# A change to a kernel

A Trainium2 kernel in raw Bass. Each change is traced through the code before it is run; then its result is given, and at the end why.

## The inputs

From the reference program:

~~~python
D_MODEL = 1024
BATCH = 1
SEQ = 256
DEPTH = 1
DEC_BATCH = 8
DEC_SEQ = 8
PAST_LEN = 2048
PAGE_SIZE = 128
MIX_WIDTH = D_MODEL
ATTN_WIDTH = MIX_WIDTH // 2
CONV_CH = MIX_WIDTH - ATTN_WIDTH
N_HEADS = 8
HEAD_DIM = ATTN_WIDTH // N_HEADS
MOBA_BLOCK = 256
MOBA_TOPK = 3
Q_CHUNK = 32
CONV_K = 31
GN_GROUPS = 8
D_FF = ((8 * D_MODEL // 3 + 255) // 256) * 256
DEEPNORM_ALPHA = (2.0 * DEPTH) ** 0.25
DEEPNORM_BETA = (8.0 * DEPTH) ** -0.25
LN_EPS = 1e-5
NEG_INF = -1e30
kernel_name = 'hymba_moba_conformer_macaron_decoder_step'
_drawn_inputs = setup_inputs
def setup_inputs(seed: int = 0) -> dict:
    key = jax.random.key(seed)
    ks = jax.random.split(key, 32)
    n_pages = PAST_LEN // PAGE_SIZE
    n_pool = (DEC_BATCH * n_pages * 5) // 4
    f32 = jnp.float32
    def nrm(k, shape, s):
        return jax.random.normal(k, shape, f32) * s
    w_in = nrm(ks[8], (DEPTH, D_MODEL, 3 * ATTN_WIDTH + 2 * CONV_CH), D_MODEL ** -0.5)
    w_in = w_in.at[:, :, 2 * ATTN_WIDTH:3 * ATTN_WIDTH].multiply(DEEPNORM_BETA)
    page_table = jax.random.permutation(ks[5], n_pool)[:DEC_BATCH * n_pages].reshape(DEC_BATCH, n_pages).astype(jnp.int32)
    return {
        'x_prompt': nrm(ks[0], (BATCH, SEQ, D_MODEL), 1.0),
        'x_sample': nrm(ks[1], (DEC_BATCH, DEC_SEQ, D_MODEL), 1.0),
        'cache_k': nrm(ks[2], (DEPTH, n_pool, N_HEADS, PAGE_SIZE, HEAD_DIM), 1.0),
        'cache_v': nrm(ks[3], (DEPTH, n_pool, N_HEADS, PAGE_SIZE, HEAD_DIM), 1.0),
        'state_conv': nrm(ks[4], (DEPTH, DEC_BATCH, CONV_K - 1, CONV_CH), 1.0),
        'page_table': page_table,
        'c_prompt': nrm(ks[6], (BATCH, D_MODEL), 1.0),
        'c_sample': nrm(ks[7], (DEC_BATCH, D_MODEL), 1.0),
        'w_ada': nrm(ks[9], (DEPTH, D_MODEL, 9 * D_MODEL), D_MODEL ** -0.5),
        'b_ada': nrm(ks[10], (DEPTH, 9 * D_MODEL), 0.02),
        'ffn1_wg': nrm(ks[11], (DEPTH, D_MODEL, D_FF), D_MODEL ** -0.5),
        'ffn1_wu': nrm(ks[12], (DEPTH, D_MODEL, D_FF), D_MODEL ** -0.5),
        'ffn1_wd': nrm(ks[13], (DEPTH, D_FF, D_MODEL), D_FF ** -0.5 * DEEPNORM_BETA),
        'w_in': w_in,
        'w_dw': nrm(ks[14], (DEPTH, CONV_K, CONV_CH), CONV_K ** -0.5),
        'b_dw': nrm(ks[15], (DEPTH, CONV_CH), 0.02),
        'gn_g': 1.0 + nrm(ks[16], (DEPTH, CONV_CH), 0.05),
        'gn_b': nrm(ks[17], (DEPTH, CONV_CH), 0.02),
        'beta_attn': 1.0 + nrm(ks[18], (DEPTH, ATTN_WIDTH), 0.05),
        'beta_conv': 1.0 + nrm(ks[19], (DEPTH, CONV_CH), 0.05),
        'w_out': nrm(ks[20], (DEPTH, MIX_WIDTH, D_MODEL), MIX_WIDTH ** -0.5 * DEEPNORM_BETA),
        'ffn2_wg': nrm(ks[21], (DEPTH, D_MODEL, D_FF), D_MODEL ** -0.5),
        'ffn2_wu': nrm(ks[22], (DEPTH, D_MODEL, D_FF), D_MODEL ** -0.5),
        'ffn2_wd': nrm(ks[23], (DEPTH, D_FF, D_MODEL), D_FF ** -0.5 * DEEPNORM_BETA),
        'ln_g': 1.0 + nrm(ks[24], (DEPTH, 3, D_MODEL), 0.05),
        'ln_b': nrm(ks[25], (DEPTH, 3, D_MODEL), 0.02),
    }
def setup_inputs(seed=0):
    import zlib
    import numpy as np
    out = dict(_drawn_inputs(seed))
    spreads = {}
    factors = {'b_dw': 8.0, 'gn_g': 7.606, 'gn_b': 22.089, 'beta_attn': 64.0, 'beta_conv': 8.0}
    for name, (base, spread) in spreads.items():
        noise = np.random.default_rng([zlib.crc32(name.encode()), seed]).standard_normal(out[name].shape)
        drawn = base * np.exp(spread * noise) if base else spread * noise
        out[name] = __import__('jax').numpy.asarray(drawn.astype(out[name].dtype))
    for name, factor in factors.items():
        out[name] = (out[name] * factor).astype(out[name].dtype)
    return out
~~~

## The kernel

This version passes the check below. Parts that the changes do not touch are left out, as marked.

~~~python
from contextlib import ExitStack
import numpy as np
import concourse.bass as bass
from concourse import mybir
F32 = mybir.dt.float32
F32R = mybir.dt.float32r
I32 = mybir.dt.int32
U32 = mybir.dt.uint32
ALU = mybir.AluOpType
ACT = mybir.ActivationFunctionType
AX = mybir.AxisListType.X
AXY = mybir.AxisListType.XY
P = 128
D = 1024
NCH = D // P
# ... lines 16 to 18 left out
T = SEQ + NS
# ... lines 20 to 33 left out
EPS = 1e-5
# ... lines 35 to 37 left out
UMAX = NCH * UC
CB = ST + SEQ + DB * (ST + DT)
SB = ST + DT
QG = 32
C_ID, C_SEL, C_LN, C_GN, C_REL = 0, P, P + 16, 2 * P + 16, 3 * P + 16
# ... lines 43 to 45 left out
C_RC = C_IOTA + 8
C_M = C_RC + 8
C_EPS = C_M + 1
C_SUM = C_EPS + 1
C_SWAP = C_SUM + P
# ... lines 51 to 57 stand in the diff
    c[:, C_ID:C_ID + P] = np.eye(P)
    c[:, C_LN:C_LN + P] = 1.0 / D
    c[:, C_GN:C_GN + P] = (p[:, None] // 64 == p[None, :] // 64) / 64.0
    for at, q0, keys in ((0, 0, P), (P, P, 2 * P)):
        rel = np.arange(keys)[None, :] - (q0 + p[:, None])
        c[:, C_REL + at:C_REL + at + keys] = np.where(rel <= 0, rel, -3e34)
    for r in range(9):
        c[r::QG, C_SEL + r] = 1.0
# ... lines 66 to 69 left out
    m = 2.0 ** (-(h + 1.0))
    key = np.arange(120) - 56
    ok = (key[None, :] >= 0) & (key[None, :] <= t[:, None]) & (r[:, None] == h[:, None] % 2)
    c[:, C_OWN:C_OWN + 120] = np.where(ok, m[:, None] * (key[None, :] - t[:, None]), NEG)
    c[:, C_IOTA:C_IOTA + 8] = np.arange(8)[None, :]
# ... lines 75 to 80 stand in the diff
        for r_ in range(2):
            at = C_TURN + QG * (2 * e + r_)
            c[:, at:at + QG] = ((h[:, None] == 2 * (col[None, :QG] // 8) + e) & (r[:, None] == r_) & (t[:, None] == col[None, :QG] % 8))
    c[:, C_GSUM:C_GSUM + 2] = (p[:, None] // 64 == np.arange(2)[None, :]) / 64.0
    c[:, C_GOUT:C_GOUT + P] = p[:, None] % QG == col[None, :] // 64
# ... lines 86 to 142 left out
def slot_before(phase, u):
    if phase[0] == WIN[0]:
        if u == 0:
            return -1
        return phase[0] + u - (2 if u == WIN[2] - 1 else 3)
    if phase[0] == WOUT[0]:
        return (WIN[0] + 9, WIN[0] + 8, WIN[0] + 6, WOUT[0])[u]
# ... lines 150 to 156 stand in the diff
        def sb(name, shape, dt=F32, stack=es):
            return stack.enter_context(nc.sbuf_tensor(name, shape, dt))
        def sem(name):
            return es.enter_context(nc.semaphore(name))
        bank = es.enter_context(nc.psum_tensor("bank", [P, 8, 512], F32))
        con = sb("con", [P, C_N])
        xT = sb("xT", [P, NCH, T])
        yT = sb("yT", [P, NCH, T])
        mh = sb("mh", [P, NCH, T], F32R)
        with ExitStack() as scope:
            s_even = sb("s_even", [P, NCH * T], F32, scope)
        ml = sb("ml", [P, NCH, T], F32R)
# ... lines 169 to 181 left out
        fold_g = sb("fold_g", [P, 2, NCH, 9])
        fold_b = sb("fold_b", [P, 2, NCH, 9])
        cT = sb("cT", [P, NCH, QG])
        pages = sb("pages", [1, DB * NPG], I32)
        tmp = sb("tmp", [P, 4, T])
# ... lines 187 to 194 left out
        with ExitStack() as scope:
            yrow = sb("yrow", [P, 3, D], F32, scope)
        with ExitStack() as scope:
# ... lines 198 to 202 left out
            qb = sb("qb", [P, DB, NH, QG], F32, scope)
            qo = sb("qo", [P, DB, NHP, QG], F32, scope)
# ... lines 205 to 230 left out
        csam = tmp[:, :, :].rearrange("p a t -> p (a t)")[0:NS, 2 * T:2 * T + CC]
# ... lines 232 to 241 left out
        def kT_view(k, half):
            return kT[:, k % 2, 1024 * half:1024 * half + 1024].rearrange("p (x n q) -> p x q n", x=4, q=2)
        def bank_keys(half):
            return bank[:, 2 * half:2 * half + 2, :].rearrange("p b (x q n) -> p (b x) q n", x=2, q=2)
        ident = con[:, C_ID:C_ID + P]
        lnones = con[:, C_LN:C_LN + P]
        gnones = con[:, C_GN:C_GN + P]
        ld_c, c_t, ld_ident = sem("ld_c"), sem("c_t"), sem("ld_ident")
        ld_con, ld_par, ld_x, ld_pages, ld_state = sem("ld_con"), sem("ld_par"), sem("ld_x"), sem("ld_pages"), sem("ld_state")
        raw_in = [sem(f"raw_in{k}") for k in range(RING)]
        kv_in = [sem(f"kv_in{k}") for k in range(KV_RING)]
        w_hi, w_lo, w_used, ada_used = sem("w_hi"), sem("w_lo"), sem("w_used"), sem("ada_used")
        ada_in = [sem("ada_in0"), sem("ada_in1")]
        wo_in = [sem("wo_in0"), sem("wo_in1")]
        par_t, x_t, c_zero, c_silu, par_ready, x_in = (sem(n) for n in ("par_t", "x_t", "c_zero", "c_silu", "par_ready", "x_in"))
        ada_row, ada_t, ada_out = (sem(n) for n in ("ada_row", "ada_t", "ada_out"))
        m_ready, mh_ready, ml_ready, ax_ready, y_ready = (sem(n) for n in ("m_ready", "mh_ready", "ml_ready", "ax_ready", "y_ready"))
# ... lines 259 to 265 stand in the diff
        h_ready = [sem("h_ready1"), sem("h_ready2")]
        hh_ready = [sem("hh_ready1"), sem("hh_ready2")]
        hl_ready = [sem("hl_ready1"), sem("hl_ready2")]
        n_ready = sem("n_ready")
        dve_step, act_step, pool_step = sem("dve_step"), sem("act_step"), sem("pool_step")
        win_mm, sig_ready, glu_ready, u_out = (sem(n) for n in ("win_mm", "sig_ready", "glu_ready", "u_out"))
        tok_t, tok_out, st_t, st_in, gl_t, gl_out = (sem(n) for n in ("tok_t", "tok_out", "st_t", "st_in", "gl_t", "gl_out"))
        pad_ready, conv_ready = sem("pad_ready"), sem("conv_ready")
        ps_mm, ps_ready, pmax_ready, pexp, pp_ready, pp_t, pp_out, pv_mm, pv_out = (
            sem(n) for n in ("ps_mm", "ps_ready", "pmax_ready", "pexp", "pp_ready", "pp_t", "pp_out", "pv_mm", "pv_out"))
        q_zero, q_ready = sem("q_zero"), sem("q_ready")
        gs_copy, gsum_ready, gate_mm, nmax_ready, swap_mm, rsum_mm, ri_ready = (
            sem(n) for n in ("gs_copy", "gsum_ready", "gate_mm", "nmax_ready", "swap_mm", "rsum_mm", "ri_ready"))
        kt_ready, kt_low, kt_high, k_used, s_evac, own_ready, eb_ready, ex_ready, pt_ready, pt_evac, v_used, av_evac = (
            sem(n) for n in ("kt_ready", "kt_low", "kt_high", "k_used", "s_evac", "own_ready", "eb_ready", "ex_ready",
                             "pt_ready", "pt_evac", "v_used", "av_evac"))
        acc_ready, acc_evac, at_mm = sem("acc_ready"), sem("acc_evac"), sem("at_mm")
        conv_prompt, conv_sample = sem("conv_prompt"), sem("conv_sample")
        gm_mm, gc_ready, gq_ready, gv_mm, gs_ready, gx_ready, gy_ready = (
            sem(n) for n in ("gm_mm", "gc_ready", "gq_ready", "gv_mm", "gs_ready", "gx_ready", "gy_ready"))
        gr_ready, ge_mm = sem("gr_ready"), sem("ge_mm")
        ysum_step = sem("ysum_step")
        fold_step, fold_ready = sem("fold_step"), sem("fold_ready")
        out_t, out_row, stored = sem("out_t"), sem("out_row"), sem("stored")
        stored_early, stored_conv = sem("stored_early"), sem("stored_conv")
# ... lines 291 to 305 left out
        def page_numbers(b, engine=mybir.EngineType.SP):
            _, page = nc.values_load_multi_w_load_instructions(
# ... lines 308 to 310 left out
        def load_pages(eng, cache, kvi, page, xs=range(4)):
            slot = kv_raw(kvi)
            for x in xs:
                src = i["cache_" + cache][0][bass.ds(page[2 * x], 1)]
                if cache == "k":
                    eng.dma_start(slot[:, 512 * x:512 * x + 512], src.rearrange("a h (g r) d -> (a h g) (r d)", r=8)).then_inc(kv_in[kv_slot(kvi)], 16)
                else:
                    eng.dma_start(slot[x:P:4, :].rearrange("p (h f) -> p h f", h=NH),
                                  src.rearrange("a h (g r) d -> g (a h) (r d)", r=4)).then_inc(kv_in[kv_slot(kvi)], 16)
        @block.sync
        def _(sp):
            sp.dma_start(con[:, 0:C_LN], i["consts"][:, 0:C_LN]).then_inc(ld_ident, 16)
            def slot_of(phase, u):
                return (phase[1] + u) % RING
            def load(phase, u, src, size, wait):
# ... lines 326 to 328 left out
                sp.dma_start(raw[:, k, 0:size].rearrange("p (k c) -> p k c", c=UC), src).then_inc(raw_in[k], 16)
# ... lines 330 to 365 left out
            sp.dma_start(con[:, C_LN:C_N], i["consts"][:, C_LN:C_N]).then_inc(ld_con, 16)
# ... lines 367 to 414 left out
            for u in range(2, WOUT[2]):
                load(WOUT, u, cols(i["w_out"], slice(UC * u, UC * u + UC)), NCH * UC, (v_used, 24 + u - 1))
# ... lines 417 to 419 left out
            for n in range(6):
                half, tt = n // 3, n % 3
                w = P if tt < 2 else NS
                c = slice(512 * half, 512 * half + 512)
                sp.wait_ge(out_row, n + 1)
                dst = o["y_prompt"][0, P * tt:P * tt + P, c] if tt < 2 else o["y_sample"].rearrange("b t f -> (b t) f")[:, c]
                sp.dma_start(dst, yrow[0:w, tt, c]).then_inc(stored, 16)
# ... lines 427 to 430 left out
        def _(pool):
            def y_sums(n):
                for q in range(1, 4):
# ... lines 434 to 436 left out
                    pool.tensor_tensor(tmp[:, 3, :], yT[:, 0, :] if q == 1 else tmp[:, 3, :], yT[:, q, :], ALU.add).then_inc(ysum_step, 1)
            def late_sum(n, q):
# ... lines 439 to 443 left out
                pool.tensor_tensor(tmp[:, 3, :], yT[:, 4, :] if q == 5 else tmp[:, 3, :], yT[:, q, :], ALU.add).then_inc(ysum_step, 1)
            def square_sum(n, q):
                pool.wait_ge(sq_ready, 8 * n + q + 1)
                if q > 1:
                    pool.wait_ge(sqsum_step, 6 * n + q - 1)
                pool.tensor_tensor(tmp[:, 2, :], tmp[:, 0, :] if q == 1 else tmp[:, 2, :], tmp[:, q % 2, :], ALU.add).then_inc(sqsum_step, 1)
            def norm(n):
                y_sums(n)
                for q in range(1, 5):
                    square_sum(n, q)
                late_sum(n, 5)
# ... lines 455 to 464 stand in the diff
            pool.dma_start(prow[0:72, 0, :], i["b_ada"].rearrange("o (r f) -> (o r) f", f=P)).then_inc(ld_par, 16)
            pool.dma_start(prow[72:96, 0, :], i["ln_g"].rearrange("o j (r f) -> (o j r) f", f=P)).then_inc(ld_par, 16)
            pool.dma_start(prow[96:120, 0, :], i["ln_b"].rearrange("o j (r f) -> (o j r) f", f=P)).then_inc(ld_par, 16)
            for n, name in enumerate(("b_dw", "gn_g", "gn_b", "beta_attn", "beta_conv")):
# ... lines 469 to 474 left out
            for n in range(2):
                pool.tensor_tensor(fold_g[:, n], sc[:, n], par1[:, 72 + 8 * n:80 + 8 * n].unsqueeze(2).to_broadcast([P, 8, 9]), ALU.mult)
                ins = pool.tensor_tensor(fold_b[:, n], sc[:, n], par1[:, 96 + 8 * n:104 + 8 * n].unsqueeze(2).to_broadcast([P, 8, 9]), ALU.mult)
# ... lines 478 to 482 left out
            pool.tensor_scalar(par1[:, 72:88], par1[:, 72:88], ALPHA, None, ALU.mult)
            pool.tensor_scalar(par1[:, 96:112], par1[:, 96:112], ALPHA, None, ALU.mult).then_inc(fold_ready, 1)
# ... lines 485 to 492 left out
            for c in range(1, NCC):
                pool.wait_ge(glu_ready, c + 1)
                acc_c = yT[:, NCC + c, :]
                sam = cbuf[:, c, ST + SEQ:CB].rearrange("p (b k) -> p b k", b=DB)
                for k in range(TAPS):
                    w = dwT[:, NCC * k + c:NCC * k + c + 1]
                    to = acc_c if k == 0 else tmp[:, k % 2, :]
                    more = (par2[:, c:c + 1], ALU.mult, ALU.add) if k == 0 else (None, ALU.mult)
# ... lines 501 to 512 left out
        def _(act):
            def hi(phase, u, size=NCH * UC, more=0):
# ... lines 515 to 528 left out
                act.copy(wh(slot_w(phase, u))[:, 0:size], landed(phase, u)[:, 0:size]).then_inc(w_hi, 1)
# ... lines 530 to 536 left out
            def ada_rows(a, a_, b=4):
# ... lines 538 to 540 left out
                act.copy(rows[:, a_ % 2, :], bank[:, b + a_ % 2, 0:UC]).then_inc(ada_row, 1)
            def split_m(u):
                for n in mod_chunks(u):
                    act.wait_ge(m_ready, n + 1)
                    act.copy(mh[:, n, :], yT[:, n, :]).then_inc(mh_ready, 1)
            for u in range(ADA0):
                ada_rows(u, u)
                if u == X_AT:
                    for n in range(6):
                        act.wait_ge(x_t, n + 1)
                        tt, half = n // 2, n % 2
                        w = P if tt < 2 else NS
                        act.copy(xT[:, 4 * half:4 * half + 4, P * tt:P * tt + w],
# ... lines 554 to 558 left out
            def up(ffn, phase, down):
                gr, sr, hr, hhr = g_ready[ffn], silu_ready[ffn], h_ready[ffn], hh_ready[ffn]
                def body(pair, pair_):
# ... lines 562 to 567 left out
                    for cc in range(2):
# ... lines 569 to 574 left out
                        act.activation(tmp[:, cc, :], bank[:, cc, 0:T], ACT.Silu).then_inc(sr, 1)
# ... lines 576 to 579 left out
                    for cc in range(2):
                        act.wait_ge(hr, 2 * pair + cc + 1)
                        act.copy(hh[:, bass.ds(2 * pair + cc, 1), :].rearrange("p a t -> p (a t)"), tmp[:, 2 + cc, :]).then_inc(hhr, 1)
# ... lines 583 to 585 left out
            def square(n, q):
# ... lines 587 to 592 left out
                act.activation(tmp[:, q % 2, :], yT[:, q, :], ACT.Square).then_inc(sq_ready, 1)
# ... lines 594 to 604 left out
                    if u == 9:
                        square(n, 4)
                        square(n, 5)
            def norm(n, first, meanwhile=lambda: None):
                act.wait_ge(ld_con, 16)
# ... lines 610 to 622 stand in the diff
                        act.wait_ge(m_ready, 8 * (1 + n) + q + 1)
                        act.copy(mh[:, q, :], uT[:, q, :]).then_inc(mh_ready, 1)
                    elif q % 2:
                        continue
                    act.wait_ge(xn_ready, 8 * n + q + 1)
                    act.activation(xT[:, q, :], yT[:, q, :], ACT.Identity, scale=par1[:, 72 + 8 * n + q:73 + 8 * n + q],
                                   bias=par1[:, 96 + 8 * n + q:97 + 8 * n + q]).then_inc(x_ready, 1)
# ... lines 630 to 632 left out
            def tokens_out(e):
# ... lines 634 to 636 left out
                act.copy(tok[:, :, f:f + 256], bank[:, 4, :].rearrange("p (g c) -> p g c", g=2)).then_inc(tok_out, 1)
                act.wait_ge(tok_t, 2 * e + 2)
                act.copy(sam[:, f:f + 256], bank[0:NS, 5, 0:256]).then_inc(tok_out, 1)
            def queries_spread():
                act.wait_ge(u_out, 12)
                act.wait_ge(q_zero, 2)
                for e in range(2):
                    act.copy(qo[64 * e:64 * e + 64, :, :, 24 * e:24 * e + DT].rearrange("p b m t -> p m b t"),
                             uT[64 * e:64 * e + 64, 0:NHP, SEQ:T].rearrange("p m (b t) -> p m b t", b=DB))
                for r in range(2):
                    for e in range(2):
                        at = 16 * e + 8 * r
                        ins = act.copy(qb[64 * r:64 * r + 64, :, :, :].rearrange("p b (m e) c -> p m e b c", e=2)[:, :, e, :, at:at + DT],
                                       uT[64 * e:64 * e + 64, 0:NHP, SEQ:T].rearrange("p m (b t) -> p m b t", b=DB))
                ins.then_inc(q_ready, 1)
            def glu_rows():
                act.wait_ge(gl_t, 1)
                act.copy(cout, bank[0:ST, 6, :]).then_inc(gl_out, 1)
                act.wait_ge(gl_t, 2)
                act.copy(csam, bank[0:NS, 7, :]).then_inc(gl_out, 1)
            def prompt_exp(h):
                act.wait_ge(pmax_ready, h + 1)
                for q, (a, b) in enumerate(((0, P), (P, 3 * P))):
                    ins = act.activation(ps_[:, h % 3, a:b], ps_[:, h % 3, a:b], ACT.Exp, bias=pm[:, h % 3, q:q + 1],
                                         accum_out=pz[:, h % 3, q:q + 1])
                ins.then_inc(pexp, 1)
            def prompt_turned(h):
# ... lines 664 to 666 left out
                act.copy(ppT[:, h % 2, :], bank[:, 7, 0:384]).then_inc(pp_out, 1)
            def prompt_out(m):
                act.wait_ge(pv_mm, 2 * m + 2)
                act.copy(yT[:, m, 0:SEQ], bank[:, 5, 256:512]).then_inc(pv_out, 1)
            for u, b in enumerate(WIN_ORDER):
                for cc in range(2):
# ... lines 673 to 675 left out
                    src = bank[:, 2 * (u % 2) + cc, 0:T]
                    if c >= 16:
                        act.activation(yT[:, c - 16, :], src, ACT.Sigmoid).then_inc(sig_ready, 1)
                    elif c < 4:
                        act.mul(uT[:, c, :], src, HD ** -0.5).then_inc(u_out, 1)
                    elif c < 12:
                        act.copy(uT[:, c, :], src).then_inc(u_out, 1)
# ... lines 683 to 715 left out
            def keys_low(j, between={}):
# ... lines 717 to 721 left out
                for k in range(8):
# ... lines 723 to 728 left out
                    act.copy(kT_view(k, 0), bank_keys(0)).then_inc(kt_low, 1)
# ... lines 730 to 747 left out
            def probs_turned(j):
                for r in range(4):
                    act.wait_ge(pt_ready, 5 * j + r + 1)
                    act.copy(pT[:, 512 * r:512 * r + 512], bank[:, 4 + r % 2, :]).then_inc(pt_evac, 1)
                act.wait_ge(pt_ready, 5 * j + 5)
                act.copy(po[:, :], bank[0:NS, 6, 0:2 * P]).then_inc(pt_evac, 1)
# ... lines 754 to 757 left out
            def group_squares():
                act.wait_ge(stored_conv, 16 * DB)
                for c in range(NCC):
                    act.wait_ge(gc_ready, c + 1)
                    act.activation(tmp[:, c, :], yT[:, NCC + c, :], ACT.Square).then_inc(gq_ready, 1)
# ... lines 763 to 777 left out
            act.activation(tmp[:, 0, :], bank[:, 0, 0:T], ACT.Sqrt, bias=con[:, C_EPS:C_EPS + 1]).then_inc(gs_ready, 1)
            hi(WOUT, 0)
            act.wait_ge(ge_mm, NCC)
            for c in range(NCC):
                act.wait_ge(gx_ready, c + 1)
                act.activation(tmp[:, c, :], yT[:, NCC + c, :], ACT.Silu, scale=par2[:, 4 + c:5 + c], bias=par2[:, 8 + c:9 + c]).then_inc(gy_ready, 1)
                act.wait_ge(gy_ready, c + 1)
                act.mul(mh[:, NCC + c, :], tmp[:, c, :], par2[:, 16 + c:17 + c]).then_inc(mh_ready, 1)
# ... lines 786 to 790 left out
            for c in range(NHP):
                act.mul(mh[:, c, :], yT[:, c, :], par2[:, 12 + c:13 + c]).then_inc(mh_ready, 1)
# ... lines 793 to 803 left out
        def _(dve):
            step = [0]
            def link(ins):
                ins.then_inc(dve_step, 1)
                step[0] = step[0] + 1
                dve.wait_ge(dve_step, step[0])
            def lo(phase, u, size=NCH * UC, more=0):
# ... lines 811 to 815 left out
                dve.tensor_tensor(wl(slot_w(phase, u))[:, 0:size], landed(phase, u)[:, 0:size], wh(slot_w(phase, u))[:, 0:size].bitcast(F32),
                                  ALU.subtract).then_inc(w_lo, 1)
# ... lines 818 to 827 left out
            def ada_turn(a, a_, b=6):
                dve.wait_ge(ada_t, a + 1)
                at = 2 * (ADA_ORDER[a] if isinstance(a, int) and a < len(ADA_ORDER) else a)
                dve.tensor_tensor(adaT[:, bass.ds(at, 2), :], bank[:, b + a_ % 2, 0:18].rearrange("p (c r) -> p c r", c=2),
                                  par1[:, bass.ds(at, 2)].unsqueeze(2).to_broadcast([P, 2, 9]), ALU.add).then_inc(ada_out, 1)
            def half_gate(sub):
                g = adaT[:, (3 * sub + 2) * NCH:(3 * sub + 3) * NCH, :]
                link(dve.tensor_scalar(g, g, 0.5, None, ALU.mult))
            def samples(ap):
                return ap[:, SEQ:T].rearrange("p (b t) -> p b t", b=DB)
            def vec(sub, kind, n):
                return adaT[:, (3 * sub + kind) * NCH + n, :]
            def per_seq(v):
                return v[:, 1:9].unsqueeze(2).to_broadcast([P, DB, DT])
            def modulate(sub, n):
                x, y = xT[:, n, :], yT[:, n, :]
                sc, sh = vec(sub, 1, n), vec(sub, 0, n)
                dve.tensor_scalar(y[:, 0:SEQ], x[:, 0:SEQ], sc[:, 0:1], sh[:, 0:1], ALU.mult, ALU.add)
                link(dve.tensor_tensor(samples(y), samples(x), per_seq(sc), ALU.mult))
                dve.tensor_tensor(samples(y), samples(y), per_seq(sh), ALU.add).then_inc(m_ready, 1)
            def low(n, count, src=yT):
                dve.wait_ge(mh_ready, count)
                dve.tensor_tensor(ml[:, n, :], src[:, n, :], mh[:, n, :].bitcast(F32), ALU.subtract).then_inc(ml_ready, 1)
            def add_residual(sub, n, src, ready):
                dve.wait_ge(*ready)
                g = vec(sub, 2, n)
                dve.scalar_tensor_tensor(yT[:, n, 0:SEQ], src[:, 0:SEQ], g[:, 0:1], xT[:, n, 0:SEQ], ALU.mult, ALU.add)
                link(dve.tensor_tensor(samples(yT[:, n, :]), samples(src), per_seq(g), ALU.mult))
                dve.tensor_tensor(samples(yT[:, n, :]), samples(yT[:, n, :]), samples(xT[:, n, :]), ALU.add).then_inc(y_ready, 1)
            def up(ffn, phase, down):
                sr, ur, hr, hhr, hlr = silu_ready[ffn], u_ready[ffn], h_ready[ffn], hh_ready[ffn], hl_ready[ffn]
                def body(pair, pair_):
# ... lines 860 to 868 left out
                    for cc in range(2):
# ... lines 870 to 873 left out
                        dve.tensor_tensor(tmp[:, 2 + cc, :], bank[:, 2 + cc, 0:T], tmp[:, cc, :], ALU.mult).then_inc(hr, 1)
# ... lines 875 to 877 left out
                    for cc in range(2):
                        dve.wait_ge(hhr, 2 * pair + cc + 1)
                        f = bass.ds(2 * pair + cc, 1)
                        dve.tensor_tensor(hl[:, f, :].rearrange("p a t -> p (a t)"), tmp[:, 2 + cc, :],
                                          hh[:, f, :].rearrange("p a t -> p (a t)").bitcast(F32), ALU.subtract).then_inc(hlr, 1)
                up_pairs(dve, body)
            def shift(n):
                sums = bank[:, NORM_BANKS[n][0]:NORM_BANKS[n][0] + 1, 0:T].to_broadcast([P, 2, T])
                dve.wait_ge(shift_ready, n + 1)
                for q in (2, 3):
                    x = xT[:, 2 * q:2 * q + 2, :]
                    dve.scalar_tensor_tensor(x, sums, -2.0, x, ALU.mult, ALU.add).then_inc(xs_ready, 1)
                for q in (0, 1):
                    y = yT[:, 2 * q:2 * q + 2, :]
                    dve.scalar_tensor_tensor(y, sums, -2.0, y, ALU.mult, ALU.add).then_inc(yc_ready, 1)
                dve.wait_ge(xs_ready, 2 * n + 2)
            def down(sub, phase, nxt, n0):
                dve.wait_ge(*((ax_ready, 1) if sub == 0 else (x_ready, 16)))
# ... lines 896 to 909 stand in the diff
                            add_residual(sub, n, bank[:, 4 + 2 * (nb % 2) + cc, :],
                                         (n_ready, n0 + nb + 1) if cc == 0 else (w_used, phase[0] + u + 1))
# ... lines 912 to 934 stand in the diff
                        scale(q + 1)
                    if n < 2:
                        dve.wait_ge(xn_ready, 8 * n + q + 1)
                        y, m = yT[:, q, :], uT[:, q, :]
                        g, b = fold_g[:, n, q, :], fold_b[:, n, q, :]
                        dve.tensor_scalar(m[:, 0:SEQ], y[:, 0:SEQ], g[:, 0:1], b[:, 0:1], ALU.mult, ALU.add)
                        link(dve.tensor_tensor(samples(m), samples(y), per_seq(g), ALU.mult))
# ... lines 942 to 944 left out
                    elif q % 2:
                        dve.wait_ge(xn_ready, 8 * n + q + 1)
                        dve.tensor_scalar(xT[:, q, :], yT[:, q, :], par1[:, 72 + 8 * n + q:73 + 8 * n + q],
                                          par1[:, 96 + 8 * n + q:97 + 8 * n + q], ALU.mult, ALU.add).then_inc(xd_ready, 1)
# ... lines 949 to 971 left out
            def conv_taps(first, last):
                sum_c = yT[:, NCC, :]
                for k in range(first, last):
                    sam = cbuf[:, 0, ST + SEQ:CB].rearrange("p (b k) -> p b k", b=DB)[:, :, k:k + DT]
                    w = dwT[:, NCC * k:NCC * k + 1]
                    if k == 0:
                        dve.tensor_scalar(sum_c[:, 0:SEQ], cbuf[:, 0, k:k + SEQ], w, par2[:, 0:1], ALU.mult, ALU.add).then_inc(conv_prompt, 1)
                        dve.tensor_scalar(samples(sum_c), sam, w, par2[:, 0:1], ALU.mult, ALU.add).then_inc(conv_sample, 1)
                    else:
                        dve.wait_ge(conv_prompt, k)
                        dve.scalar_tensor_tensor(sum_c[:, 0:SEQ], cbuf[:, 0, k:k + SEQ], w, sum_c[:, 0:SEQ], ALU.mult, ALU.add).then_inc(conv_prompt, 1)
                        dve.wait_ge(conv_sample, k)
                        dve.scalar_tensor_tensor(samples(sum_c), sam, w, samples(sum_c), ALU.mult, ALU.add).then_inc(conv_sample, 1)
            def prompt_scores(h):
# ... lines 986 to 989 left out
                dve.scalar_tensor_tensor(sc, con[:, C_REL:C_REL + 384], 2.0 ** -(h + 1), bank[:, 6, 0:384], ALU.mult, ALU.add).then_inc(ps_ready, 1)
# ... lines 991 to 993 left out
            def prompt_probs(h):
# ... lines 995 to 997 left out
                dve.tensor_scalar(ps_[:, h % 3, P:3 * P], ps_[:, h % 3, P:3 * P], pr[:, h % 3, 1:2], None, ALU.mult).then_inc(pp_ready, 1)
            lo(WIN, 2)
            for u, b in enumerate(WIN_ORDER):
                for cc in range(2):
# ... lines 1002 to 1006 left out
                    if win_kind(u) == 1:
# ... lines 1008 to 1010 left out
                        src = bank[:, 2 * (u % 2) + cc, :]
                        dve.tensor_tensor(cbuf[:, c, ST:ST + SEQ], src[:, 0:SEQ], yT[:, c, 0:SEQ], ALU.mult)
                        dve.tensor_tensor(cbuf[:, c, ST + SEQ:CB].rearrange("p (b k) -> p b k", b=DB)[:, :, ST:SB],
                                          samples(src), samples(yT[:, c, :]), ALU.mult).then_inc(glu_ready, 1)
# ... lines 1015 to 1023 left out
            def score_chunk(j, g):
# ... lines 1025 to 1032 left out
                dve.scalar_tensor_tensor(sc, con[:, C_POS:C_POS + 512], con[:, C_M:C_M + 1], sbk, ALU.mult, ALU.add).then_inc(s_evac, 1)
# ... lines 1034 to 1083 left out
            def sums_ready(j):
                dve.wait_ge(rsum_mm, j + 1)
                dve.reciprocal(ri[:, j % 2, :], bank[:, 6, 320:322]).then_inc(ri_ready, 1)
# ... lines 1087 to 1095 left out
            for j in range(1, 4):
# ... lines 1097 to 1104 left out
                if j == 3:
                    for c in range(NCC):
                        dve.wait_ge(gm_mm, c + 1)
                        y = yT[:, NCC + c, :]
                        dve.tensor_tensor(y, y, bank[:, c, 0:T], ALU.subtract).then_inc(gc_ready, 1)
# ... lines 1110 to 1113 left out
            dve.reciprocal(tmp[:, 1, :], tmp[:, 0, :]).then_inc(gr_ready, 1)
            for c in range(NCC):
                dve.wait_ge(ge_mm, c + 1)
                y = yT[:, NCC + c, :]
                dve.tensor_tensor(y, y, bank[:, c, 0:T], ALU.mult).then_inc(gx_ready, 1)
            def low_mix(n, src, at):
                c = MIX_ORDER[n]
                dve.wait_ge(mh_ready, 16 + n + 1)
                dve.scalar_tensor_tensor(ml[:, c, :], src, par2[:, at:at + 1], mh[:, c, :].bitcast(F32), ALU.mult, ALU.subtract).then_inc(ml_ready, 1)
            lo(WOUT, 0)
            for c in range(NCC):
                low_mix(c, tmp[:, c, :], 16 + c)
            lo(WOUT, 1)
            for c in range(NHP):
                low_mix(NCC + c, yT[:, c, :], 12 + c)
            dve.wait_ge(x_ready, 8)
            for u in range(WOUT[2]):
                lo(*((WOUT, u + 2) if u < 2 else (UP2, u - 2)))
                if u == 2:
                    shift(1)
# ... lines 1134 to 1137 left out
            up(1, UP2, DN2)
            down(2, DN2, None, 8)
            norm(2)
            for n in range(6):
                dve.wait_ge(out_t, n + 1)
                half, tt = n // 3, n % 3
                w = P if tt < 2 else NS
                dve.tensor_copy(yrow[0:w, tt, 512 * half:512 * half + 512], bank[0:w, 2 + n, :]).then_inc(out_row, 1)
        @block.tensor
        def _(pe):
            pe.wait_ge(ld_ident, 16)
            pe.wait_ge(ld_c, 32)
            pe.transpose(bank[:, 0, 384:456], prow[0:72, 3, :], ident[0:72, 0:72]).then_inc(c_t, 1)
            def turn_params():
                pe.wait_ge(ld_par, 16 * 9)
                pe.transpose(bank[:, 1, 0:120], prow[0:120, 0, :], ident[0:120, 0:120])
                pe.transpose(bank[:, 1, 128:148], prow[0:20, 1, :], ident[0:20, 0:20])
                pe.transpose(bank[:, 1, 256:380], prow[0:TAPS * NCC, 2, :], ident[0:124, 0:124]).then_inc(par_t, 1)
            def turn_x():
                pe.wait_ge(ld_x, 32)
                pe.wait_ge(par_ready, 2)
                for n in range(6):
                    tt, half = n // 2, n % 2
                    w = P if tt < 2 else NS
                    if n >= 4:
                        pe.wait_ge(x_in, n - 3)
                    for c in range(4):
                        ins = pe.transpose(bank[:, n % 4, P * c:P * c + w], xrow[0:w, tt, 512 * half + P * c:512 * half + P * c + P], ident[0:w, 0:w])
                    ins.then_inc(x_t, 1)
            def ada_turn(a, a_, b=6):
# ... lines 1168 to 1170 left out
                for cc in range(2):
                    ins = pe.matmul(bank[:, b + a_ % 2, 9 * cc:9 * cc + 9], rows[:, a_ % 2, P * cc:P * cc + P], con[:, C_SEL:C_SEL + 9],
                                    start=True, stop=True)
                ins.then_inc(ada_t, 1)
            def ada_product(a, a_, src, arrived, b=4):
# ... lines 1176 to 1178 left out
                for kk in range(NCH):
                    g = QG * (kk % 4)
                    ins = pe.matmul(bank[g:g + QG, b + a_ % 2, 0:UC], cT[:, kk, :], src[:, UC * kk:UC * kk + UC], start=kk < 4, stop=kk >= 4)
# ... lines 1182 to 1216 left out
            def up(ffn, phase, ml0):
                gr, sr, ur, hr = g_ready[ffn], silu_ready[ffn], u_ready[ffn], h_ready[ffn]
                def body(pair, pair_):
                    if pair_ == 0 and ffn == 1:
                        pe.wait_ge(w_lo, phase[0] + 2)
                        products([(2 * x + cc, slot_w(phase, x), cc, ((gr, ur)[x], w_used)[cc]) for x in range(2) for cc in range(2)],
                                 m_parts(range(NCH)), lambda n: pe.wait_ge(ml_ready, ml0 + n + 1))
                        return
                    for x in range(2):
                        u, u_ = 2 * pair + x, 2 * pair_ + x
                        pe.wait_ge(w_lo, phase[0] + u + 1)
                        if pair_ == 0 and x == 0:
                            products([(cc, slot_w(phase, u_), cc, (gr, w_used)[cc]) for cc in range(2)],
                                     m_parts(range(NCH)), lambda n: pe.wait_ge(ml_ready, ml0 + n + 1))
                        for cc in range(2):
                            if pair_:
                                pe.wait_ge((sr, hr)[x], 2 * pair + cc - 1)
                            if pair_ or x:
                                ins = product(2 * x + cc, slot_w(phase, u_), cc, m_parts(range(NCH)))
# ... lines 1236 to 1243 left out
            def shift(n):
                pe.wait_ge(ld_con, 16)
                pe.wait_ge(ysum_step, 5 * n + 3)
                pe.matmul(bank[:, NORM_BANKS[n][0], 0:T], lnones, tmp[:, 3, :], start=True, stop=True).then_inc(shift_ready, 1)
            def down(ffn, phase, n0):
# ... lines 1249 to 1251 left out
                for u in range(phase[2]):
# ... lines 1253 to 1260 left out
                    for cc in range(2):
                        if nb >= 2 and third == 0:
                            pe.wait_ge(y_ready, n0 + 2 * (nb - 2) + cc + 1)
                        ready = (lambda n: pe.wait_ge(hlr, 8 * third + n + 1)) if nb == 0 and cc == 0 else None
                        parts = [(kk, hh[:, 8 * third + kk, :], hl[:, 8 * third + kk, :]) for kk in range(DN_CHUNKS[third])]
                        ins = product(4 + 2 * (nb % 2) + cc, slot_w(phase, u), cc, parts, start=third == 0, stop=third == 2, ready=ready)
                        if cc:
# ... lines 1268 to 1274 stand in the diff
            def keep_clock(b, count):
# ... lines 1276 to 1290 stand in the diff
            pe.wait_ge(ld_con, 16)
            norm(0)
            pe.wait_ge(w_lo, WIN[0] + 2)
            products([(2 * u + cc, slot_w(WIN, u), cc, (win_mm, w_used)[cc]) for u in range(2) for cc in range(2)],
                     m_parts(range(NCH)), lambda n: pe.wait_ge(ml_ready, 8 + n + 1))
            def evacuated(u, cc):
                return ((u_out, glu_ready, sig_ready)[win_kind(u)], win_count(u, cc))
            def turn_state():
                pe.wait_ge(ld_state, 32)
                for g in range(2):
                    for c in range(NCC):
                        ins = pe.transpose(bank[:, 4 + g, 120 * c:120 * c + 120], strow[:, g, P * c:P * c + P], ident[0:120, 0:120])
                    ins.then_inc(st_t, 1)
            def turn_tokens(e):
# ... lines 1305 to 1312 left out
                for pg in range(2):
                    for c in range(2):
                        ins = pe.transpose(bank[:, 4, 256 * pg + P * c:256 * pg + P * c + P], uT[:, at + c, P * pg:P * pg + P], ident)
                ins.then_inc(tok_t, 1)
                for c in range(2):
                    ins = pe.transpose(bank[0:NS, 5, P * c:P * c + P], uT[:, at + c, SEQ:T], ident)
                ins.then_inc(tok_t, 1)
            def turn_glu():
                pe.wait_ge(glu_ready, NCC)
                pe.wait_ge(ps_ready, NH)
                for c in range(NCC):
                    ins = pe.transpose(bank[0:ST, 6, P * c:P * c + P], cbuf[:, c, SEQ:SEQ + ST], ident)
# ... lines 1325 to 1327 left out
                for c in range(NCC):
                    ins = pe.transpose(bank[0:NS, 7, P * c:P * c + P], gsam[:, c, :], ident)
# ... lines 1330 to 1337 left out
            def prompt_turn(h):
# ... lines 1339 to 1341 left out
                for n in range(3):
                    ins = pe.transpose(bank[:, 7, P * n:P * n + P], ps_[:, h % 3, P * n:P * n + P], ident)
# ... lines 1344 to 1376 left out
            def turn_keys(j, k, half):
                n, slot = 8 * j + k, kv_raw(keys_at(j, k))
                if n:
                    pe.wait_ge(kt_high if half else kt_low, n)
# ... lines 1381 to 1427 left out
            def parities(ready, count, matrix, at, src, n, done):
                pe.wait_ge(ready, count)
                pe.matmul(bank[:, 6, at:at + n], con[:, matrix:matrix + P], src, start=True, stop=True).then_inc(done, 1)
# ... lines 1431 to 1504 left out
            def group_means():
# ... lines 1506 to 1508 left out
                for c in range(NCC):
                    pe.matmul(bank[:, c, 0:T], gnones, yT[:, NCC + c, :], start=True, stop=True).then_inc(gm_mm, 1)
            def group_variances():
                for c in range(NCC):
                    pe.wait_ge(gq_ready, c + 1)
                    ins = pe.matmul(bank[QG * c:QG * c + QG, 0, 0:T], con[:, C_GSUM:C_GSUM + QG], tmp[:, c, :], start=True, stop=True)
                ins.then_inc(gv_mm, 1)
            def group_scales():
                pe.wait_ge(gr_ready, 1)
                for c in range(NCC):
                    pe.matmul(bank[:, c, 0:T], con[QG * c:QG * c + QG, C_GOUT:C_GOUT + P], tmp[QG * c:QG * c + QG, 1, :],
# ... lines 1520 to 1533 left out
            for u in range(2, WOUT[2]):
                pe.wait_ge(w_lo, WOUT[0] + u + 1)
                for cc in range(2):
# ... lines 1537 to 1539 left out
                    if u == 2 and cc == 0:
                        shift(1)
            norm(1)
            up(1, UP2, 24)
            down(1, DN2, 16)
            norm(2)
            for n in range(6):
                half, tt = n // 3, n % 3
                w = P if tt < 2 else NS
                for c in range(4):
                    if tt == 0:
                        pe.wait_ge(*((xd_ready, 2 * half + c // 2 + 1) if c % 2 else (x_ready, 16 + 2 * half + c // 2 + 1)))
                    ins = pe.transpose(bank[0:w, 2 + n, P * c:P * c + P], xT[:, 4 * half + c, P * tt:P * tt + w], ident)
                ins.then_inc(out_t, 1)
_INS = ["x_prompt", "x_sample", "cache_k", "cache_v", "state_conv", "page_table", "c_prompt", "c_sample", "w_ada", "b_ada",
        "ffn1_wg", "ffn1_wu", "ffn1_wd", "w_in", "w_dw", "b_dw", "gn_g", "gn_b", "beta_attn", "beta_conv", "w_out",
        "ffn2_wg", "ffn2_wu", "ffn2_wd", "ln_g", "ln_b"]
_OUTS = [("y_prompt", (1, SEQ, D)), ("y_sample", (DB, DT, D)), ("k_prompt_new", (1, 1, SEQ // PAGE, NH, PAGE, HD)),
         ("v_prompt_new", (1, 1, SEQ // PAGE, NH, PAGE, HD)), ("conv_prompt_new", (1, 1, ST, CC)),
         ("k_sample_new", (1, DB, NH, DT, HD)), ("v_sample_new", (1, DB, NH, DT, HD)), ("conv_sample_new", (1, DB, ST, CC))]
def kernel(**inputs):
# ... lines 1561 to 1563 left out
    arrays, ins, outs = {}, {}, {}
# ... lines 1565 to 1567 left out
        ins[name] = nc.dram_tensor(f"in_{name}", a.shape, mybir.dt.from_np(a.dtype), kind="ExternalInput").ap()
# ... lines 1569 to 1572 left out
    return tuple(r.results[0][f"out_{name}"] for name, _ in _OUTS)
~~~

## The check

Each version is built for the chip and then run in the instruction-level simulator with its race detector on. The run must end, and the outputs must be finite and agree with the reference within bounds. A version can fail by a data race, a semaphore race, a deadlock, NaN or inf, wrong values, a read of memory that it has not written, or a refusal by the build. The simulator fills memory that was never written with NaN and refuses most reads of bytes that still belong to an earlier tile. The race detector takes semaphore waits and drains, with what follows from them, as order. Queue order serves between TensorE's matmuls and transposes, except in the row-tile case below; on another engine it does not order a compute instruction's write after an earlier compute instruction's read, whatever the distance. It also counts as data races, when nothing orders them, two engines on one PSUM bank and 32-partition quadrant, reads included; two matmuls from different row tiles of one tiling mode into one bank and quadrant; and two Pool instructions in which different Q7 cores both read or both write the same 16 partitions, the cores being counted from each operand's start partition. A wait on an engine's compute instruction covers its earlier compute instructions. Most reads of SBUF or PSUM bytes last written under another tensor's name are refused, padding included.

## Change 1, to the kernel above

~~~diff
--- before.py
+++ after.py
@@ -51,7 +51,8 @@
 C_TURN = C_SWAP + P
 C_GSUM = C_TURN + P
 C_GOUT = C_GSUM + QG
-C_N = C_GOUT + P
+C_EPSQ = C_GOUT + P
+C_N = C_EPSQ + 1
 def constants():
     c = np.zeros((P, C_N), np.float32)
     p = np.arange(P)
@@ -75,6 +76,7 @@
     c[:, C_RC:C_RC + 8] = m[:, None] * (BLK * np.arange(8)[None, :] - PAST + (r - t)[:, None])
     c[:, C_M] = m
     c[:, C_EPS] = EPS
+    c[:, C_EPSQ] = EPS / QG ** 2
     c[:, C_SUM:C_SUM + P] = (h[:, None] == h[None, :]) & (t[:, None] == t[None, :])
     c[:, C_SWAP:C_SWAP + P] = (h[:, None] == h[None, :]) & (t[:, None] == t[None, :]) & (r[:, None] != r[None, :])
     for e in range(2):
@@ -150,7 +152,8 @@
     if phase[0] == UP2[0] and u < 4:
         return (WOUT[0] + 1, WOUT[0] + 2, WOUT[0] + 3, UP2[0])[u]
     return phase[0] + u - SLOTS
-NORM_BANKS = ((6, 4, 5), (4, 5, 6), (6, 4, 5))
+NORM_BANKS = ((6, 4, 5, 6, 7), (4, 5, 6, 7, 4), (6, 4, 5, 6, 7))
+NSPREAD = T // 4
 def build(nc, i, o):
     es = ExitStack()
     with es:
@@ -259,7 +262,8 @@
         shift_ready, xs_ready, mean_ready, yc_ready, sq_ready, sqsum_step, var_ready, std_ready, xn_ready, x_ready = (
             sem(n) for n in ("shift_ready", "xs_ready", "mean_ready", "yc_ready", "sq_ready", "sqsum_step", "var_ready", "std_ready",
                              "xn_ready", "x_ready"))
-        rest_ready, dsq_ready, vd_ready, yd_ready, pd_ready, xd_ready = (sem(n) for n in ("rest_ready", "dsq_ready", "vd_ready", "yd_ready", "pd_ready", "xd_ready"))
+        rest_ready, dsq_ready, vd_ready, yd_ready, nr_ready, spread_mm, xd_ready = (
+            sem(n) for n in ("rest_ready", "dsq_ready", "vd_ready", "yd_ready", "nr_ready", "spread_mm", "xd_ready"))
         g_ready = [sem("g_ready1"), sem("g_ready2")]
         silu_ready = [sem("silu_ready1"), sem("silu_ready2")]
         u_ready = [sem("u_ready1"), sem("u_ready2")]
@@ -455,10 +459,6 @@
                 square_sum(n, 5)
                 late_sum(n, 6)
                 square_sum(n, 6)
-                pool.wait_ge(rest_ready, n + 1)
-                pool.wait_ge(sq_ready, 8 * n + 8)
-                for q in range(4, NCH):
-                    pool.tensor_tensor(yT[:, q, :], yT[:, q, :], tmp[:, 3, :], ALU.subtract).then_inc(pd_ready, 1)
             def scale_x():
                 pool.wait_ge(h_ready[0], 2)
                 pool.tensor_scalar(xT[:, :, :], xT[:, :, :], ALPHA, None, ALU.mult).then_inc(ax_ready, 1)
@@ -610,13 +610,11 @@
                 act.activation(warm[:, :], con[:, C_EPS:C_EPS + 1], ACT.Sqrt)
                 for q in range(first, NCH):
                     square(n, q)
-                act.wait_ge(mean_ready, n + 1)
+                act.wait_ge(rest_ready, n + 1)
                 act.wait_ge(sqsum_step, 6 * n + 6)
-                act.copy(tmp[:, 3, :], bank[:, NORM_BANKS[n][1], 0:T]).then_inc(rest_ready, 1)
-                act.wait_ge(rest_ready, n + 1)
-                act.activation(tmp[:, 0, :], tmp[:, 3, :], ACT.Square).then_inc(dsq_ready, 1)
+                act.activation(tmp[:, 0, 0:NSPREAD], bank[:, NORM_BANKS[n][2], 0:NSPREAD], ACT.Square).then_inc(dsq_ready, 1)
                 act.wait_ge(vd_ready, n + 1)
-                act.activation(tmp[:, 0, :], tmp[:, 0, :], ACT.Sqrt, bias=con[:, C_EPS:C_EPS + 1]).then_inc(std_ready, 1)
+                act.activation(tmp[:, 0, 0:NSPREAD], tmp[:, 0, 0:NSPREAD], ACT.Sqrt, scale=QG ** -2.0, bias=con[:, C_EPSQ:C_EPSQ + 1]).then_inc(std_ready, 1)
                 meanwhile()
                 for q in range(NCH):
                     if n < 2:
@@ -896,14 +894,14 @@
                 for u in range(phase[2]):
                     nb, third = down_unit(u)
                     last = u == phase[2] - 1
+                    if u == 7:
+                        shift(sub)
                     if u + SLOTS < phase[2]:
                         lo_down(phase, u + SLOTS)
                     elif nxt is not None and not last:
                         lo(nxt, u + SLOTS - phase[2])
                     if phase is DN1 and u % 2 == 0:
                         ada_turn(down_ada(u), down_ada(u), b=2)
-                    if u == 6:
-                        shift(sub)
                     if third == 2:
                         for cc in range(2):
                             n = 2 * nb + cc
@@ -912,23 +910,28 @@
                             if nxt is not None and last and cc == 0:
                                 lo(nxt, u + SLOTS - phase[2])
             def norm(n):
-                d = tmp[:, 3:4, :].to_broadcast([P, 2, T])
+                d = bank[:, NORM_BANKS[n][1]:NORM_BANKS[n][1] + 1, 0:T].to_broadcast([P, 2, T])
+                scales = bank[:, NORM_BANKS[n][4], 0:T]
+                small = (tmp[:, 0, 0:NSPREAD], tmp[:, 1, 0:NSPREAD])
                 def centre(q):
                     y = yT[:, 2 * q:2 * q + 2, :]
                     dve.tensor_tensor(y, y, d, ALU.subtract).then_inc(yd_ready, 1)
-                dve.wait_ge(rest_ready, n + 1)
-                centre(0)
                 dve.wait_ge(var_ready, n + 1)
                 dve.wait_ge(dsq_ready, n + 1)
-                dve.tensor_tensor(tmp[:, 0, :], bank[:, NORM_BANKS[n][2], 0:T], tmp[:, 0, :], ALU.subtract).then_inc(vd_ready, 1)
+                dve.tensor_tensor(small[0], bank[:, NORM_BANKS[n][3], 0:NSPREAD], small[0], ALU.subtract).then_inc(vd_ready, 1)
+                dve.wait_ge(mean_ready, n + 1)
+                centre(0)
+                dve.wait_ge(std_ready, n + 1)
+                dve.reciprocal(small[1], small[0]).then_inc(nr_ready, 1)
                 centre(1)
-                dve.wait_ge(std_ready, n + 1)
-                link(dve.reciprocal(tmp[:, 1, :], tmp[:, 0, :]))
+                dve.wait_ge(spread_mm, n + 1)
                 dve.wait_ge(fold_ready, 2)
                 def scale(q):
                     y = yT[:, q, :]
-                    dve.wait_ge(*((yd_ready, 2 * n + q // 2 + 1) if q < 4 else (pd_ready, 4 * n + q - 3)))
-                    dve.tensor_tensor(y, y, tmp[:, 1, :], ALU.mult).then_inc(xn_ready, 1)
+                    if q in (3, 5):
+                        centre(q // 2 + 1)
+                    dve.wait_ge(yd_ready, 4 * n + q // 2 + 1)
+                    dve.tensor_tensor(y, y, scales, ALU.mult).then_inc(xn_ready, 1)
                 scale(0)
                 for q in range(NCH):
                     if q + 1 < NCH:
@@ -1268,7 +1271,7 @@
                             ins.then_inc(w_used, 1)
                         elif third == 2:
                             ins.then_inc(n_ready, 1)
-                        if u == 6 and cc == 0:
+                        if u == 7 and cc == 0:
                             shift(2 * ffn)
                     if ffn == 0 and u % 2 == 0:
                         ada_turn(down_ada(u), down_ada(u), b=2)
@@ -1276,15 +1279,28 @@
                 for _ in range(count):
                     pe.matmul(bank[:, b, 0:T], lnones, con[:, C_REL:C_REL + T], start=True, stop=True)
             def norm(n):
-                _, d, e = NORM_BANKS[n]
+                _, full, rest, sq, out = NORM_BANKS[n]
+                def spread(b, src, start):
+                    for g in range(4):
+                        ins = pe.matmul(bank[QG * g:QG * g + QG, b, 0:NSPREAD], lnones[:, 0:QG], src[:, NSPREAD * g:NSPREAD * g + NSPREAD],
+                                        start=start, stop=not start)
+                    return ins
                 pe.wait_ge(ysum_step, 5 * n + 5)
-                pe.matmul(bank[:, d, 0:T], lnones, tmp[:, 3, :], start=True, stop=False)
+                pe.matmul(bank[:, full, 0:T], lnones, tmp[:, 3, :], start=True, stop=False)
+                spread(rest, tmp[:, 3, :], True)
                 pe.wait_ge(sqsum_step, 6 * n + 6)
-                pe.matmul(bank[:, e, 0:T], lnones, tmp[:, 2, :], start=True, stop=False)
+                spread(sq, tmp[:, 2, :], True)
                 pe.wait_ge(y_ready, 8 * n + 8)
-                pe.matmul(bank[:, d, 0:T], lnones, yT[:, 7, :], start=False, stop=True).then_inc(mean_ready, 1)
+                spread(rest, yT[:, 7, :], False).then_inc(rest_ready, 1)
+                pe.matmul(bank[:, full, 0:T], lnones, yT[:, 7, :], start=False, stop=True).then_inc(mean_ready, 1)
                 pe.wait_ge(sq_ready, 8 * n + 8)
-                pe.matmul(bank[:, e, 0:T], lnones, tmp[:, 1, :], start=False, stop=True).then_inc(var_ready, 1)
+                spread(sq, tmp[:, 1, :], False).then_inc(var_ready, 1)
+                keep_clock(2, 3)
+                pe.wait_ge(nr_ready, n + 1)
+                for g in range(4):
+                    ins = pe.matmul(bank[:, out, NSPREAD * g:NSPREAD * g + NSPREAD], lnones[QG * g:QG * g + QG, :], tmp[QG * g:QG * g + QG, 1, 0:NSPREAD],
+                                    start=True, stop=True)
+                ins.then_inc(spread_mm, 1)
                 keep_clock(2, 10)
             up(0, UP1, 0)
             down(0, DN1, 0)
~~~

### Trace

1. Hunks in order.
- Constants: new column `C_EPSQ`, `C_N` one larger.
- `constants()`: fills it with `EPS / QG ** 2`.
- `NORM_BANKS` becomes five-wide (shift, full, rest, sq, out); `NSPREAD = T // 4`.
- Semaphores: `pd_ready` goes; `nr_ready` and `spread_mm` come.
- Pool: the subtraction over chunks 4 to 7 is removed, with its waits on `rest_ready` and `sq_ready`.
- ACT: the copy of the mean to `tmp[:, 3, :]` goes; Square and Sqrt work on 80 columns.
- DVE `down`: `shift(sub)` moves from u=6 to the head of u=7.
- DVE `norm`: the mean and the scales are now read from PSUM; `centre(2)` and `centre(3)` are called from `scale`.
- PE `down`: the shift matmul moves to u=7.
- PE `norm`: column-tiled spread matmuls into rest and sq, then four K=32 matmuls into out.

2. Constants. Who writes the new column before ACT reads it? `c[:, C_EPSQ] = EPS / QG ** 2` fills it, and `con[:, C_LN:C_N]` loads it under `ld_con`. ACT's norm begins with `act.wait_ge(ld_con, 16)`. The read is covered, and 4 bytes a partition is negligible growth.

3. Arithmetic. T = 256 + 64 = 320, so NSPREAD = 80 and 4 x 80 = 320. Spread group g puts column sums over D of columns 80g to 80g+79 on partitions 32g to 32g+31, all 32 rows alike. ACT computes sqrt(var/1024 + EPS/1024) = std/32, and the reciprocal is 32/std. The out matmul sums 32 equal rows times 1/1024: 32 x 32/std/1024 = 1/std. The values are sound.

4. Spread matmuls: is `start` safe? Each g writes a different quadrant of one bank, and the Trainium skill's PSUM page makes the cleared region bank by quadrant. The group on quadrant g opens once with `start=True` and closes with `yT[:, 7, :]` or `tmp[:, 1, :]`. These matmuls have K=128, so they are column tiles only, which may share a bank.

5. Bank reuse in norm(0), tuple (6, 4, 5, 6, 7). `ysum_step` 5 comes after the Pool sums through chunk 6. Those sums need chunks 4 to 6, whose residuals were read from banks 4, 5 and 6. Bank 7 (chunk 7) is free after `y_ready` 8. ACT reads bank 5 after `rest_ready`; DVE reads bank 6 after `var_ready` and `dsq_ready`. Both readers start after the final spread write of their bank. `mean_ready` orders the full bank before `centre(0)`.

6. The small chain. `nr_ready` is incremented by the reciprocal, which waits on `std_ready`; PE waits for `nr_ready` n+1, and DVE then waits for `spread_mm`. The cycle PE, ACT, DVE, PE has no missing increment. `tmp[:, 1, 0:80]` is overwritten by the reciprocal. PE's read of that slot ended at `var_ready`, and Pool's read at `sqsum_step` 6n+6, which ACT waited for before `dsq_ready`. Both are ordered.

7. The out matmuls. Are the four matmuls ordered with one another?
   `ins = pe.matmul(bank[:, out, NSPREAD * g:NSPREAD * g + NSPREAD], lnones[QG * g:QG * g + QG, :], tmp[QG * g:QG * g + QG, 1, 0:NSPREAD], ...)`
   - g=0: rows 0-31, row tile 0, output on all 128 partitions of bank 7, columns 0-79.
   - g=1: rows 32-63, row tile 32, same bank, same four quadrants, columns 80-159.
   - g=3: rows 96-127, row tile 96, columns 240-319.
   
   The contraction is 32 rows and the output 128 columns each time, so the tiling mode is one and only the row tile differs. Disjoint columns do not help: the PSUM page states that two TensorE writes from different row tiles into one bank and quadrant collide, and that software must synchronise them. Queue order does not serve across row tiles of one tiling mode in one bank and quadrant. No wait stands inside the loop, and only the last matmul carries `.then_inc(spread_mm, 1)`. This is an unordered bank conflict on every schedule, first in norm(0). The older `group_scales` also uses row tiles, but writes `bank[:, c, 0:T]`, a separate bank per row tile.

8. DVE reads of the full bank now last longer. Who writes that bank next? After norm(0), `products` waits for every `ml_ready` up to 16, and low part 7 follows `scale(7)` in DVE, hence all centres. Turns into bank 4 come later in PE order. For norm(1) the same wait on `ml_ready` precedes `up` and `down`. Nothing is open there.

9. norm(2) has no such wait. PE's final loop writes `bank[0:w, 2 + n, ...]`; for n=2, tt=2, that is bank 4, the full bank of `NORM_BANKS[2]`. Waits occur only at tt=0: for half 0, `xd_ready` 2 and `x_ready` 18, meaning chunks 0 to 3.
   DVE order: loop q=3 runs `scale(4)`, then increments `xd_ready` to 2; loop q=4 calls `scale(5)`, whose `centre(3)` reads bank 4. That read follows the increment PE waited for. So PE's transposes into bank 4, partitions 0-63, are unordered with DVE's `centre(3)`. Formerly ACT read this bank early. This is a second race.
   Bank 7 at n=5 follows `xd_ready` 4, after `scale(7)`, so the scales are safe.

10. Centre counts. `yd_ready` now rises four per norm: 4n + q//2 + 1. `scale(3)` issues centre(2) and `scale(5)` issues centre(3). At q=2, `4n+2` is met by centre(1); at q=4, 4n+3 by centre(2); at q=6, 4n+4 by centre(3). No trip waits for a centre not yet issued. Removing the Pool block leaves no printed wait on `pd_ready`.

11. Shift move. DVE shifts at the head of u=7, and PE after its u=7, cc=0 product. Whether bank 6 is free at that point depends on `down_unit` and the PE waits in lines 1253 to 1260, which are left out. No finding rests on them.

12. Weighing. The four row-tiled matmuls into one bank conflict certainly and first, at norm(0). The bank 4 race at the output transposes comes later in the program. Both are of the same class, and the arithmetic itself is right. The forecast is a data race reported as a PSUM conflict.

Verdict before the run: it fails with a data race (chance of passing: 3 in 100).

### Result

The version failed with a data race.

~~~text
PsumBankConflict: PSUM bank conflict (core 0): PE WRITE(bank) and the earlier PE WRITE(bank) both use PSUM bank 7, partitions 0-31, and nothing orders them: the earlier instruction is PE instruction #1995 and engine PE is only synchronized with PE instructions through #1991. PSUM collision: two Tensor Engine matmuls from different row tiles (stationary operands at SBUF partitions 0 and 32, tiling mode 32x128) write the same PSUM bank quadrant (partitions 0-127 and 0-127) without ordering. The PE array runs different row tiles of one tiling mode concurrently; on trn2 this is NRT error 1004 (PSUM_COLLISION) at 4 or more fp32 columns per matmul and silently wrong sums at 1-2 columns.
Prior Instruction I-7449 :  PE Matmult wait:S[nr_ready]>=1 out=[dt.float32@bank_set+3584:[[4096, 128], [1, 80]]] in=[dt.float32@tmp_set+320:[[1280, 32], [1, 80]], dt.float32@con_set+144:[[1979, 32], [1, 128]]] start_tensor_calc=True stop_tensor_calc=True tile_size=(32, 128) tile_position=(0, 0) 
Current Instruction I-7450 :  PE Matmult out=[dt.float32@bank_set+3664:[[4096, 128], [1, 80]]] in=[dt.float32@tmp_set+41280:[[1280, 32], [1, 80]], dt.float32@con_set+63472:[[1979, 32], [1, 128]]] start_tensor_calc=True stop_tensor_calc=True tile_size=(32, 128) tile_position=(32, 0) 
~~~

## Trying a fix

Step 7: the message's bank 7, partitions 0-31 and SBUF rows 0 and 32 are g=0 and g=1 of the `spread_mm` loop. Each row tile needs a completion wait on its predecessor. Step 9's bank 4 race needs PE to wait for the last `centre`.

~~~diff
--- before.py
+++ after.py
@@ -925,5 +925,5 @@
                 dve.reciprocal(small[1], small[0]).then_inc(nr_ready, 1)
                 centre(1)
-                dve.wait_ge(spread_mm, n + 1)
+                dve.wait_ge(spread_mm, 4 * n + 4)
                 dve.wait_ge(fold_ready, 2)
                 def scale(q):
@@ -1299,7 +1299,8 @@
                 pe.wait_ge(nr_ready, n + 1)
                 for g in range(4):
-                    ins = pe.matmul(bank[:, out, NSPREAD * g:NSPREAD * g + NSPREAD], lnones[QG * g:QG * g + QG, :], tmp[QG * g:QG * g + QG, 1, 0:NSPREAD],
-                                    start=True, stop=True)
-                ins.then_inc(spread_mm, 1)
+                    if g:
+                        pe.wait_ge(spread_mm, 4 * n + g)
+                    pe.matmul(bank[:, out, NSPREAD * g:NSPREAD * g + NSPREAD], lnones[QG * g:QG * g + QG, :], tmp[QG * g:QG * g + QG, 1, 0:NSPREAD],
+                              start=True, stop=True).then_inc(spread_mm, 1)
                 keep_clock(2, 10)
             up(0, UP1, 0)
@@ -1563,4 +1564,6 @@
                 half, tt = n // 3, n % 3
                 w = P if tt < 2 else NS
+                if n == 2:
+                    pe.wait_ge(yd_ready, 12)
                 for c in range(4):
                     if tt == 0:
~~~

Each out matmul after g=0 waits for the one before, so no two row tiles are in flight together. `spread_mm` gains four per norm, and DVE waits for `4 * n + 4`. Three norms of four centres give `yd_ready` 12 before PE reuses bank 4, and DVE reaches it without PE's output transposes. The remaining risk is a bank reuse in left-out lines, chiefly in norm(1) and around the moved shift, which the first fault may have hidden. Chance of passing: 84 in 100.

The patched version passed the check.

The run confirms that waits between the four row tiles clear the conflict and that the patched version passes; it was not run on a chip. This cures the fault: the matmuls no longer share bank 7, or bank 4 in norm(1), at the same time. It gives up their overlap. The `yd_ready` wait closes step 9's conflict by the code, but no run tested that hunk alone. No other printed place needs the same mend.

## Why change 1 failed

The rule that decides is in the PSUM page of the Trainium skill: different row tiles may not write one bank and quadrant together, and software has to synchronise them. Before the change, the norm matmuls contracted all 128 partitions, so queue order was enough between them.

A chip would be harmed: the skill measured error 1004 from 4 fp32 columns per matmul, and here there are 80 (not run).

The trace in hindsight. Step 7 decided it, and its finding holds. The arithmetic of step 3 and the four `yd_ready` counts per norm in step 10 also hold when recounted.

Step 9's second race, `centre(3)` against the n=2 transposes, was not reported: the first run stopped in norm(0), and the patched version already had the wait. By the code it is real. Before the change ACT copied the mean to `tmp[:, 3, :]`, so no late centre read the bank.

Step 11 left the moved shift open on left-out lines. The patched version keeps that move and passes, which settles it for the checker only.

To carry over. When a matmul is split into slices of the contraction partitions, check that no two row tiles of one tiling mode write one PSUM bank and quadrant unless the later one is ordered after the earlier by a wait or an explicit drain; disjoint columns of one bank do not separate them. When a reader moves from SBUF to PSUM, also check the next writer of that bank.
